# A change to a kernel

A Trainium2 kernel in Tile. Each change is traced through the code before it is run; then its result is given, and at the end why.

## The reference

~~~python
import math
import jax, jax.numpy as jnp
from jax import lax
import numpy as np
D_MODEL = 1024
BATCH = 1
SEQ = 1024
DEPTH = 1
S5_WIDTH = D_MODEL // 2
S5_GROUP = 16
S5_GROUPS = S5_WIDTH // S5_GROUP
S5_STATE = 64
ATTN_HEADS = 8
HEAD_DIM = 64
ATTN_WIDTH = ATTN_HEADS * HEAD_DIM
Q_BLOCK = 128
FFN_HIDDEN = int(math.ceil(8 * D_MODEL / 3 / 256)) * 256
N_ADA = 6
RMS_EPS = 1e-6
IN_SIZES = (S5_WIDTH, ATTN_WIDTH, ATTN_WIDTH, ATTN_WIDTH, D_MODEL, D_MODEL)
IN_SPLITS = tuple(int(s) for s in np.cumsum(IN_SIZES)[:-1])
IN_WIDTH = int(sum(IN_SIZES))
kernel_name = "hybrid_s5_stickbreaking_adaln_block"
def rmsnorm(x, g):
    xf = x.astype(jnp.float32)
    xf = xf * lax.rsqrt(jnp.mean(xf * xf, axis=-1, keepdims=True) + RMS_EPS)
    return (xf * g.astype(jnp.float32)).astype(x.dtype)
def modulate(h, shift, scale):
    return h * (1.0 + scale) + shift
def _linear_recurrence(e1, e2):
    a1, b1 = e1
    a2, b2 = e2
    return a2 * a1, a2 * b1 + b2
def s5_branch(u, lam_re, lam_im, log_dt, b_re, b_im, c_re, c_im, d_skip, w_glu, b_glu):
    bsz, seq, _ = u.shape
    uf = u.astype(jnp.float32).reshape(bsz, seq, S5_GROUPS, S5_GROUP)
    lam = lax.complex(lam_re.astype(jnp.float32), lam_im.astype(jnp.float32))
    dt = jnp.exp(log_dt.astype(jnp.float32))[:, None]
    lam_bar = jnp.exp(lam * dt)
    b = lax.complex(b_re.astype(jnp.float32), b_im.astype(jnp.float32))
    b_bar = ((lam_bar - 1.0) / lam)[..., None] * b
    bu = jnp.einsum('btgi,gpi->btgp', uf.astype(jnp.complex64), b_bar)
    a = jnp.broadcast_to(lam_bar, bu.shape)
    _, states = lax.associative_scan(_linear_recurrence, (a, bu), axis=1)
    cmat = lax.complex(c_re.astype(jnp.float32), c_im.astype(jnp.float32))
    y = jnp.einsum('btgp,gip->btgi', states, cmat).real + d_skip.astype(jnp.float32) * uf
    y = jax.nn.gelu(y.reshape(bsz, seq, S5_WIDTH))
    y = y * jax.nn.sigmoid(y @ w_glu.astype(jnp.float32) + b_glu.astype(jnp.float32))
    return y.astype(u.dtype)
def stick_breaking_attention(q, k, v):
    bsz, seq, _ = q.shape
    n_blocks = seq // Q_BLOCK
    scale = 1.0 / math.sqrt(HEAD_DIM)
    qh = q.astype(jnp.float32).reshape(bsz, n_blocks, Q_BLOCK, ATTN_HEADS, HEAD_DIM)
    qh = qh.transpose(1, 0, 3, 2, 4)
    kh = k.astype(jnp.float32).reshape(bsz, seq, ATTN_HEADS, HEAD_DIM).transpose(0, 2, 1, 3)
    vh = v.astype(jnp.float32).reshape(bsz, seq, ATTN_HEADS, HEAD_DIM).transpose(0, 2, 1, 3)
    starts = jnp.arange(n_blocks, dtype=jnp.int32) * Q_BLOCK
    key_pos = jnp.arange(seq, dtype=jnp.int32)[None, :]
    def one_block(args):
        qb, t0 = args
        z = jnp.einsum('bhqd,bhkd->bhqk', qb, kh) * scale
        q_pos = t0 + jnp.arange(Q_BLOCK, dtype=jnp.int32)[:, None]
        mask = key_pos < q_pos
        log_not = jnp.where(mask, jax.nn.log_sigmoid(-z), 0.0)
        suffix = lax.cumsum(log_not, axis=3, reverse=True) - log_not
        weights = jnp.where(mask, jnp.exp(jax.nn.log_sigmoid(z) + suffix), 0.0)
        return jnp.einsum('bhqk,bhkd->bhqd', weights, vh)
    out = lax.map(one_block, (qh, starts))
    out = out.transpose(1, 0, 3, 2, 4).reshape(bsz, seq, ATTN_WIDTH)
    return out.astype(q.dtype)
def setup_inputs(seed: int = 0) -> dict:
    key = jax.random.key(seed)
    ks = jax.random.split(key, 26)
    f32 = jnp.float32
    D, L, G, P, GS = D_MODEL, DEPTH, S5_GROUPS, S5_STATE, S5_GROUP
    def nrm(k, shape, s):
        return jax.random.normal(k, shape, f32) * s
    return {
        "x": nrm(ks[0], (BATCH, SEQ, D), 1.0),
        "c": nrm(ks[1], (BATCH, D), 1.0),
        "w_ada": nrm(ks[2], (L, D, N_ADA * D), 0.1 * D ** -0.5),
        "b_ada": nrm(ks[3], (L, N_ADA * D), 0.1),
        "norm1_g": 1.0 + nrm(ks[4], (L, D), 0.01),
        "w_in": nrm(ks[5], (L, D, IN_WIDTH), D ** -0.5),
        "lam_re": -0.5 + nrm(ks[6], (L, G, P), 0.01),
        "lam_im": jnp.pi * jnp.arange(P, dtype=f32)[None, None, :] + nrm(ks[7], (L, G, P), 0.01),
        "log_dt": jax.random.uniform(ks[8], (L, G), f32, math.log(1e-3), math.log(1e-1)),
        "b_re": nrm(ks[9], (L, G, P, GS), (2.0 * GS) ** -0.5),
        "b_im": nrm(ks[10], (L, G, P, GS), (2.0 * GS) ** -0.5),
        "c_re": nrm(ks[11], (L, G, GS, P), (2.0 * P) ** -0.5),
        "c_im": nrm(ks[12], (L, G, GS, P), (2.0 * P) ** -0.5),
        "d_skip": nrm(ks[13], (L, G, GS), 1.0),
        "w_glu": nrm(ks[14], (L, S5_WIDTH, S5_WIDTH), S5_WIDTH ** -0.5),
        "b_glu": nrm(ks[15], (L, S5_WIDTH), 0.02),
        "w_a": nrm(ks[16], (L, S5_WIDTH, D), S5_WIDTH ** -0.5),
        "w_b": nrm(ks[17], (L, ATTN_WIDTH, D), ATTN_WIDTH ** -0.5),
        "w_o": nrm(ks[18], (L, D, D), D ** -0.5),
        "norm2_g": 1.0 + nrm(ks[19], (L, D), 0.01),
        "w_ffn_gate": nrm(ks[20], (L, D, FFN_HIDDEN), D ** -0.5),
        "w_ffn_up": nrm(ks[21], (L, D, FFN_HIDDEN), D ** -0.5),
        "w_ffn_down": nrm(ks[22], (L, FFN_HIDDEN, D), FFN_HIDDEN ** -0.5),
        "norm_f_g": 1.0 + nrm(ks[23], (D,), 0.01),
    }
def reference(x, c, w_ada, b_ada, norm1_g, w_in, lam_re, lam_im, log_dt, b_re, b_im, c_re, c_im,
              d_skip, w_glu, b_glu, w_a, w_b, w_o, norm2_g, w_ffn_gate, w_ffn_up, w_ffn_down, norm_f_g):
    cond = jax.nn.silu(c)
    for l in range(DEPTH):
        mod = (cond @ w_ada[l] + b_ada[l])[:, None, :]
        sh1, sc1, g1, sh2, sc2, g2 = jnp.split(mod, N_ADA, axis=-1)
        h = modulate(rmsnorm(x, norm1_g[l]), sh1, sc1)
        proj = h @ w_in[l]
        u, q, k, v, gate_a, gate_b = jnp.split(proj, IN_SPLITS, axis=-1)
        y_a = s5_branch(u, lam_re[l], lam_im[l], log_dt[l], b_re[l], b_im[l], c_re[l], c_im[l],
                        d_skip[l], w_glu[l], b_glu[l]) @ w_a[l]
        y_b = stick_breaking_attention(q, k, v) @ w_b[l]
        merged = (jax.nn.sigmoid(gate_a) * y_a + jax.nn.sigmoid(gate_b) * y_b) @ w_o[l]
        x = x + g1 * merged
        h = modulate(rmsnorm(x, norm2_g[l]), sh2, sc2)
        ffn = (jax.nn.silu(h @ w_ffn_gate[l]) * (h @ w_ffn_up[l])) @ w_ffn_down[l]
        x = x + g2 * ffn
    return rmsnorm(x, norm_f_g)
_drawn_inputs = setup_inputs
def setup_inputs(seed=0):
    import zlib
    import numpy as np
    out = dict(_drawn_inputs(seed))
    spreads = {}
    factors = {'norm1_g': 8.0,
     'lam_re': 64.0,
     'lam_im': 64.0,
     'log_dt': 64.0,
     'b_re': 64.0,
     'b_im': 64.0,
     'c_re': 64.0,
     'c_im': 64.0,
     'd_skip': 2.8,
     'w_glu': 8.0,
     'b_glu': 64.0,
     'norm2_g': 32.291,
     'norm_f_g': 32.829}
    for name, (base, spread) in spreads.items():
        noise = np.random.default_rng([zlib.crc32(name.encode()), seed]).standard_normal(out[name].shape)
        drawn = base * np.exp(spread * noise) if base else spread * noise
        out[name] = __import__('jax').numpy.asarray(drawn.astype(out[name].dtype))
    for name, factor in factors.items():
        out[name] = (out[name] * factor).astype(out[name].dtype)
    return out
~~~

## The kernel

This version passes the check below. Parts that the changes do not touch are left out, as marked.

~~~python
import math
from contextlib import ExitStack
import concourse.bass as bass
import concourse.tile as tile
from concourse import mybir
from concourse._compat import with_exitstack
from concourse.masks import make_identity
F32 = mybir.dt.float32
F32R = mybir.dt.float32r
I32 = mybir.dt.int32
AF = mybir.ActivationFunctionType
ALU = mybir.AluOpType
PSUM = bass.MemoryType.PSUM
# ... lines 14 to 22 left out
class S5:
    def __init__(self, tc, pool, work, psum, ident, lam_reT, lam_imT, log_dtT, b_re, b_im, c_re, c_im, d_skip):
        self.tc, self.nc = tc, tc.nc
        self.pool, self.work, self.psum, self.ident = pool, work, psum, ident
        self.params(lam_reT, lam_imT, log_dtT, b_re, b_im, c_re, c_im, d_skip)
    def small(self, name):
        return self.pool.tile([128, 16], F32, name=name)
# ... lines 30 to 59 left out
    def params(self, lre, lim, ldt, b_re, b_im, c_re, c_im, d_skip):
# ... lines 61 to 67 left out
        dt, ar, th, n, r = (tmp() for _ in range(5))
# ... lines 69 to 172 left out
        ps = self.psum.tile([128, 512], F32, name="s5a")
        nc.tensor.transpose(ps[0:16, 0:32], dsk, self.ident[0:32, 0:32])
        nc.vector.tensor_copy(self.dT, ps[0:16, 0:32])
    def tables(self, m):
# ... lines 177 to 180 left out
        tc_ = work.tile([128, 4, 128], F32, name="tc", bufs=2)
        tn = work.tile([128, 4, 128], F32, name="tn", bufs=2)
        p1 = work.tile([128, 4, 64], F32, name="p1", bufs=1)
        p2 = work.tile([128, 4, 64], F32, name="p2", bufs=1)
# ... lines 185 to 198 left out
        for n in (1, 2, 4):
            src, dst = slice(8 - n, 8), slice(8 - 2 * n, 8 - n)
            sh = [128, 4, n, 16]
            self.cmul(gp, er[:, :, dst], ei[:, :, dst], er[:, :, src], ei[:, :, src],
# ... lines 203 to 206 left out
        for k, e in ((0, er), (1, ei)):
            ps = self.psum.tile([128, 512], F32, name="s5a")
            for r in range(4):
                nc.tensor.transpose(ps[:, 128 * r:128 * r + 128], e[:, r].rearrange("p j i -> p (j i)"), self.ident)
            nc.scalar.copy(inj[:, k].rearrange("p r q -> p (r q)"), ps)
# ... lines 212 to 224 left out
        rt = work.tile([16, 8, 128], F32, name="rt", bufs=1)
        bst = self.bst.rearrange("p r g i -> p (r g) i")
        for h in range(2):
            ps = self.psum.tile([128, 512], F32, name="s5a")
# ... lines 229 to 232 left out
            nc.scalar.copy(rt[:, 4 * h:4 * h + 4].rearrange("p g q -> p (g q)"), ps[0:16])
        dd = work.tile([16, 8, 16], F32, name="dd", bufs=1)
# ... lines 235 to 237 left out
        v.tensor_tensor(rt[:, :, 0:16], rt[:, :, 0:16], dd, ALU.add)
        tz = work.tile([128, 8, 128], F32, name="tz")
        gp.memset(tz, 0.0)
        for j in range(8):
            eng = nc.sync if j % 2 else nc.scalar
            eng.dma_start(out=tz[16 * j:16 * j + 16, :, 16 * j:128], in_=rt[:, :, 0:128 - 16 * j])
        return tc_, tn, inj, o, tz
    def run(self, m, tabs, u_src, y_dst):
# ... lines 246 to 252 left out
        ps = []
        for k in range(2):
            p = self.psum.tile([128, 4, 128], F32, name=f"s5s{k}", bufs=1)
# ... lines 256 to 259 left out
            ps.append(p)
# ... lines 261 to 270 left out
        tt(gi, m1, m2, ALU.subtract)
# ... lines 272 to 284 left out
        self.last = gp(m4[:, :, a], gr[:, :, a], tn[:, :, a], ALU.mult)
        for g in range(2):
            q = slice(64 * g, 64 * g + 64)
            tt(h[0:64, :, g, b], m1[q, :, a], m2[q, :, a], ALU.subtract)
            tt(h[64:128, :, g, b], m3[q, :, a], m4[q, :, a], ALU.add)
        y = work.tile([128, 8, 128], F32, name="y")
        for hf in range(2):
            p = self.psum.tile([128, 512], F32, name="s5a")
            for q in range(4):
                g = 4 * hf + q
                pq = p[:, 128 * q:128 * q + 128]
                self.last_mm = nc.tensor.matmul(pq, lhsT=tz[:, g], rhs=u[:, g], start=True, stop=False)
                nc.tensor.matmul(pq, lhsT=o[:, g, 1:9].rearrange("p e i -> p (e i)"), rhs=h[:, g // 2, g % 2],
                                 start=False, stop=True)
            nc.scalar.copy(y[:, 4 * hf:4 * hf + 4].rearrange("p g c -> p (g c)"), p)
        for j in range(8):
            eng = nc.sync if j % 2 else nc.scalar
            eng.dma_start(out=y_dst.rearrange("(g i) j c -> j i g c", i=16)[j], in_=y[16 * j:16 * j + 16])
# ... lines 303 to 308 stand in the diff
WEB, WRB, OSB, ZDVE, SPOOL, HD = (2, 2, 2, (), (0, 1, 2, 3, 4, 5, 6, 7), (0, 4))
PINS = (0, 10, 24, 32, 40, 48, 55, 60)
PRODUCTS = ((0, 0), (0, 1), (1, 0))
class Turns:
    def __init__(self, *pools):
        self.pools, self.n = pools, 0
    def tile(self, shape, dtype, name):
        self.n += 1
        pool, tag = self.pools[self.n % len(self.pools)]
        return pool.tile(shape, dtype, name=tag)
class Block:
    def __init__(self, tc, ins, out):
        self.tc, self.nc = tc, tc.nc
        self.i, self.out = ins, out
        self.turn = self.turn2 = self.turn3 = self.turn4 = 0
    def pool(self, name, bufs=1, space=None, side="left"):
        if space is None:
            return self.tc.tile_pool(name=name, bufs=bufs, side=side)
        return self.tc.tile_pool(name=name, bufs=bufs, space=space)
    def weight(self, src, scale=None, lo_eng=None, hi_eng=None, first=None, ring=None):
        nc = self.nc
        if ring is None:
            ring = self.wring[self.turn % len(self.wring)]
            self.turn += 1
        pool, tag = ring
        if tag == "wx":
            st = self.wring[0][0].tile([P, 1024], F32, name="ws", bufs=2)
        else:
            st = pool.tile([P, 1024], F32, name=tag + "s", bufs=2 if tag == "w" else 1)
        h = pool.tile([P, 1024], F32R, name=tag + "h")
        l = pool.tile([P, 1024], F32R, name=tag + "l")
        ld = nc.sync.dma_start(out=st.rearrange("p (a b) -> p a b", b=src.shape[-1]) if len(src.shape) == 3 else st, in_=src)
        if first is not None:
            self.after(ld, first)
        if scale is not None:
            sv = st.rearrange("p (a b) -> p a b", b=src.shape[-1]) if len(src.shape) == 3 else st
            nc.gpsimd.tensor_tensor(sv, sv, scale, ALU.mult)
        if hi_eng is None:
            nc.scalar.copy(h, st)
        else:
            hi_eng.tensor_scalar(h, st, 1.0, 0.0, ALU.mult, ALU.add)
        (lo_eng or nc.vector).tensor_tensor(l, st, h.bitcast(F32), ALU.subtract)
        return h, l
    def rstd(self, pool, ss, n):
# ... lines 353 to 356 left out
        nc.vector.tensor_scalar(v, ss, 1.0 / 1024.0, 1e-6, ALU.mult, ALU.add)
        self.after(nc.scalar.activation(y, v, AF.Ln), self.fence)
        nc.scalar.activation(y, y, AF.Exp, scale=-0.5)
# ... lines 360 to 363 left out
        return y
    def after(self, ins, first):
        self.tc.add_manual_dep(ins.ins, first.ins.name, mybir.DependencyInfo(mybir.DependencyClass.NoSync, mybir.DependencyReason.DATA),
                               reason="order")
    def exp_ln(self, first=None):
        ins = self.tc.keep_in_program_order(self.nc.scalar.preload_act_table_set("natural_log_exp_and_others"))
        if first is not None:
            self.after(ins, first)
# ... lines 372 to 377 stand in the diff
        nc.gpsimd.memset(mask, 0.0)
        nc.gpsimd.affine_select(out=mask, in_=mask, compare_op=ALU.is_gt, fill=MASKED, base=0,
# ... lines 380 to 402 stand in the diff
        x_v = i["x"].rearrange("o (t p) d -> p (o t) d", p=P)
# ... lines 404 to 456 stand in the diff
        n = kts * 3
        j = 0
        for k in range(kts):
            for a, b in PRODUCTS:
                self.nc.tensor.matmul(ps, lhsT=w[a][:, k], rhs=act[h][:, b, k], start=(j == 0), stop=(j == n - 1))
# ... lines 462 to 482 stand in the diff
                for k in range(KT):
                    for a, b in PRODUCTS:
                        nc.tensor.matmul(ps[:, 0:256], lhsT=self.hT[t // 4][:, a, k, P * (t % 4):P * (t % 4) + P],
                                         rhs=ws[k // 4][b][:, k % 4], start=(j == 0), stop=(j == 23))
# ... lines 487 to 493 stand in the diff
        nc = self.nc
        w = self.w3(self.weight(self.in_cols(2048 + 1024 * g + P * m), first=first, ring=ring, hi_eng=(HG & 1) and g and nc.gpsimd or None, lo_eng=(HG & 2) and g and nc.gpsimd or None))
        for h in range(2):
            ps = (mm or self.mm).tile([P, 512], F32, name="mm")
            self.project(ps, w, h, self.hT)
            st = gp.tile([P, 512], F32, name="gst")
            if h:
                nc.vector.tensor_copy(st, ps)
            else:
                nc.scalar.copy(st, ps)
            nc.sync.dma_start(out=self.gD[g, P * m:P * m + P, 512 * h:512 * h + 512], in_=st)
    def qk_proj(self, hp, qp, kp, first):
        nc = self.nc
        q = [qp.tile([P, 1024], F32R, name="q") for _ in range(2)]
        k = [kp.tile([P, 2, 1024], F32R, name="k") for _ in range(2)]
        A, B = slice(0, 64), slice(64, 128)
        wq = self.w3(self.weight(self.in_cols(512 + P * hp), first=first, lo_eng=nc.gpsimd, hi_eng=HQ and nc.gpsimd, ring=self.wring[0]))
        for h in range(2):
            ps = self.mm.tile([P, 512], F32, name="mm")
            self.project(ps, wq, h, self.hT)
            s = slice(512 * h, 512 * h + 512)
            for t, a, b in ((q[0], A, B), (q[1], B, A)):
                nc.scalar.activation(t[a, s], ps[a], AF.Copy, scale=0.125)
                nc.vector.scalar_tensor_tensor(t[b, s], ps[a], 0.125, t[a, s].bitcast(F32), ALU.mult, ALU.subtract)
        wk = self.w3(self.weight(self.in_cols(1024 + P * hp), first=first, lo_eng=nc.gpsimd, hi_eng=HQ and nc.gpsimd, ring=self.wring[0]))
        for h in range(2):
            ps = self.mm.tile([P, 512], F32, name="mm")
            self.project(ps, wk, h, self.hT)
            s = slice(512 * h, 512 * h + 512)
            nc.scalar.copy(k[0][:, 0, s], ps)
            nc.vector.tensor_tensor(k[0][:, 1, s], ps, k[0][:, 0, s].bitcast(F32), ALU.subtract)
            for t, a, b in ((k[1], A, B), (k[1], B, B), (k[0], B, A)):
                nc.sync.dma_start(out=t[a, :, s].bitcast(F32), in_=k[0][b, :, s].bitcast(F32))
        return q, k
    def scores(self, q, k, i, work):
# ... lines 529 to 531 left out
        for c in reversed(range(0, n, 512)):
# ... lines 533 to 536 left out
            a = work.tile([P, 512], F32, name="wa", bufs=8)[:, 0:e - c]
            s = work.tile([P, 512], F32, name="we", bufs=WEB)[:, 0:e - c]
            r = work.tile([P, 512], F32, name="wr", bufs=WRB)[:, 0:e - c]
# ... lines 540 to 543 left out
            if f:
# ... lines 545 to 547 left out
                else:
                    nc.scalar.copy(a[:, 0:f], z[:, 0:f])
            nc.vector.tensor_scalar(s.bitcast(I32), a.bitcast(I32), 0x7FFFFFFF, None, ALU.bitwise_and)
            nc.vector.tensor_scalar(r, a, 0.0, None, ALU.max)
            nc.scalar.activation(s, s, AF.Exp, scale=-1.0)
            nc.scalar.activation(s, s, AF.Ln, bias=1.0)
# ... lines 554 to 556 left out
            (nc.gpsimd if self.turn3 % 8 in SPOOL else nc.vector).tensor_tensor(a, a, r, ALU.subtract)
# ... lines 558 to 560 left out
    def head(self, hd, q, k, V, work, wt, keep=None):
        nc = self.nc
        for I in range(4):
            w = []
            for j in range(2):
                w.append(self.scores(q, k, 2 * I + j, work))
                self.marks.append(self.z_mm)
            av = self.avp.tile([P, 512], F32, name="av")[:, 0:256]
            nk = 2 * I + 2
            for kb in range(0, nk, 2):
                ps = self.wtp.tile([P, 2, 2, P], F32, name="wtp")
                last = kb + 2 == nk
                for d in range(2):
                    c = P * ((kb + d) % 4)
                    for j in range(2):
                        if last and d == 1 and j == 0:
# ... lines 577 to 580 left out
                parts = [(0, slice(0, 2)), (1, slice(1, 2))] if last else [(slice(0, 2), slice(0, 2))]
                self.turn4 += 1
                for d, j in parts:
                    if self.turn4 % 8 in HD:
                        nc.vector.tensor_copy(h[:, d, j], ps[:, d, j])
                    else:
                        nc.scalar.copy(h[:, d, j], ps[:, d, j])
                    nc.vector.tensor_tensor(l[:, d, j], ps[:, d, j], h[:, d, j].bitcast(F32), ALU.subtract)
                order = [(0, h), (1, h), (1, l), (0, l)] if last else [(0, h), (0, l), (1, h), (1, l)]
                for n, (d, x) in enumerate(order):
                    j = slice(1, 2) if last and d else slice(0, 2)
                    nc.tensor.matmul(av[:, P * j.start:256], lhsT=V[:, kb + d, hd % 2], rhs=x[:, d, j].rearrange("p j q -> p (j q)"),
                                     start=(kb == 0 and n == 0), stop=(last and n == 3))
# ... lines 594 to 596 left out
            os = work.tile([P, 2, 256], F32, name="os", bufs=OSB)[b]
            o = os[:, 1]
            nc.scalar.copy(o, av[a])
            nc.vector.tensor_tensor(o, av[b], o, ALU.add)
            if keep is None:
                hi, lo = os[:, 0].bitcast(F32R), o.bitcast(F32R)
            else:
                hi, lo = (keep[b, t, 256 * I:256 * I + 256] for t in range(2))
            nc.gpsimd.tensor_scalar(hi, o, 1.0, 0.0, ALU.mult, ALU.add)
            nc.gpsimd.tensor_tensor(lo, o, hi.bitcast(F32), ALU.subtract)
            if keep is None:
                nc.sync.dma_start(out=self.oD[64 * hd:64 * hd + 64, :, 256 * I:256 * I + 256], in_=os)
# ... lines 609 to 623 stand in the diff
        c = 2048 + 512 * n
        t = tp.tile([P, 1024], F32, name=tags[0])
        nc.sync.dma_start(out=t.rearrange("p (a b) -> p a b", a=2), in_=self.aD[:, n:n + 2])
        nc.sync.dma_start(out=row, in_=self.i["b_ada"][0, c:c + 1024].partition_broadcast(P))
        for j in range(2):
            js = slice(512 * j, 512 * j + 512)
            ps = pp.tile([P, 512], F32, name=tags[1])
            nc.tensor.matmul(ps, lhsT=self.ones, rhs=t[:, js], start=True, stop=True)
            nc.vector.tensor_tensor(row[:, js], ps, row[:, js], ALU.add)
    def ada_cols(self, const, tp, pp):
        nc = self.nc
        ps = pp.tile([P, 512], F32, name="pa")
        for a in range(2):
            t = tp.tile([P, 1024], F32, name="ac")
            nc.sync.dma_start(out=t.rearrange("p (a b) -> p a b", a=2), in_=self.aD[:, 2 + 2 * a:4 + 2 * a])
            for k in range(KT):
                nc.tensor.matmul(ps[:, 8 * a + k:8 * a + k + 1], lhsT=t[:, P * k:P * k + P], rhs=self.ones[:, 0:1], start=True, stop=True)
        self.mod2 = const.tile([P, 16], F32, name="mod2")
        self.G2 = const.tile([P, KT], F32, name="G2")
        nc.vector.tensor_tensor(self.mod2, ps[:, 0:16], self.cols[:, 88:104], ALU.add)
        nc.vector.scalar_tensor_tensor(self.G2, self.mod2[:, 8:16], 1.0, self.cols[:, 56:64], ALU.add, ALU.mult)
    def split(self, hi, lo, src, eng=None):
        self.nc.scalar.copy(hi, src)
        (eng or self.nc.vector).tensor_tensor(lo, src, hi.bitcast(F32), ALU.subtract)
    def glu(self, yp_, y2p, tp):
# ... lines 649 to 651 left out
        for m in range(4):
            yv = y[:, m].rearrange("p (c j) -> p j c", j=8)
            for j in (0, 4):
                raw = yp_.tile([P, 4, P], F32, name="raw", bufs=2)
# ... lines 656 to 659 left out
        src = i["w_glu"][0].rearrange("(k p) n -> p k n", p=P)
        for c in range(2):
            w = self.w3(self.weight(src[:, :, 256 * c:256 * c + 256]), 256)
            for m in (2 * c, 2 * c + 1):
                wm = [t[:, :, P * (m % 2):P * (m % 2) + P] for t in w]
                for h in range(2):
                    s = slice(512 * h, 512 * h + 512)
                    ps = self.mm.tile([P, 512], F32, name="mm")
                    self.project(ps, wm, h, self.halves(yp), 4)
                    sg = tp.tile([P, 512], F32, name="sg", bufs=3)
                    self.sig = nc.scalar.activation(sg, ps, AF.Sigmoid, bias=self.cols[:, 112 + m:113 + m])
# ... lines 671 to 674 left out
    def branch_a(self, y2p, tp):
        nc, i = self.nc, self.i
        src = i["w_a"][0].rearrange("(k p) n -> p k n", p=P)
        for c in range(4):
            w = self.w3(self.weight(src[:, :, 256 * c:256 * c + 256]), 256)
            for m in (2 * c, 2 * c + 1):
                for h in range(2):
                    s = slice(512 * h, 512 * h + 512)
                    gt = tp.tile([P, 512], F32, name="sg", bufs=3)
                    nc.sync.dma_start(out=gt, in_=self.gD[0, P * m:P * m + P, s])
                    self.after(nc.scalar.activation(gt, gt, AF.Sigmoid), self.sig)
                    ps = self.mm.tile([P, 512], F32, name="mm")
# ... lines 687 to 689 left out
    def branch_b(self, ops, const, tp, pa, g1):
        nc, i = self.nc, self.i
        mg = [self.PA.tile([P, 2, KT, 512], F32R, name="pa"), self.PB.tile([P, 2, KT, 512], F32R, name="pb")]
        src = i["w_b"][0].rearrange("(k p) n -> p k n", p=P)
        ws = [self.w3(self.weight(src[:, :, 0:256]), 256)]
        for c in range(4):
            if c == 1:
                self.ada_row(g1, 0, tp, pa, ("ac", "pa"))
            if c == 2:
                self.ada_cols(const, tp, pa)
            if c < 3:
                ws.append(self.w3(self.weight(src[:, :, 256 * c + 256:256 * c + 512]), 256))
            w = ws[c]
            for m in (2 * c, 2 * c + 1):
                wm = [t[:, :, P * (m % 2):P * (m % 2) + P] for t in w]
                for h in range(2):
                    s = slice(512 * h, 512 * h + 512)
                    gt = tp.tile([P, 512], F32, name="gb", bufs=6)
                    nc.sync.dma_start(out=gt, in_=self.gD[1, P * m:P * m + P, s])
                    ma = tp.tile([P, 512], F32, name="ma", bufs=6)
                    nc.sync.dma_start(out=ma, in_=self.nD[P * m:P * m + P, s])
                    self.after(nc.scalar.activation(gt, gt, AF.Sigmoid), self.last_exp)
# ... lines 712 to 721 left out
    def attend_out(self, mg, x1, g1, const, tp, pp, tpp):
        nc, i = self.nc, self.i
        mod, G = self.mod2, self.G2
        x_v = i["x"].rearrange("o (t p) d -> p (o t) d", p=P)
        src = i["w_o"][0].rearrange("(k p) n -> p k n", p=P)
        h2, xhs = [], []
        for c in range(2):
            cs = slice(512 * c, 512 * c + 512)
            gc = g1[:, cs].unsqueeze(1).broadcast_to([P, 2, 512])
            ws = [self.w3(self.weight(src[:, 2 * a:2 * a + 2, cs], scale=gc), 512) for a in range(4)]
            for t in range(KT if c == 0 else 0):
                nc.sync.dma_start(out=x1[:, t], in_=x_v[:, t])
            for t in range(KT):
                ps = pp.tile([P, 512], F32, name="wo")
                j = 0
                for k in range(KT):
                    for a, b in PRODUCTS:
                        nc.tensor.matmul(ps, lhsT=mg[t // 4][:, a, k, P * (t % 4):P * (t % 4) + P], rhs=ws[k // 2][b][:, k % 2],
# ... lines 740 to 744 left out
                if t % 4 == 0:
                    h2.append((self.PC, self.PA)[t // 4].tile([P, 2, KT, 512], F32R, name="pa"))
                xh = tp.tile([P, 1024], F32, name="xh", bufs=XHB)
                xhs.append(xh)
                ss = const.tile([P, 1], F32, name="ss2", bufs=2)
                nc.scalar.activation(xh, x1[:, t], AF.Square, accum_out=ss)
                r = self.rstd(const, ss, 1)
                nc.scalar.mul(xh, x1[:, t], r)
                if t % 2 == 0:
                    continue
                for k in range(0, KT, 2):
# ... lines 756 to 760 left out
                    for kk in range(2):
                        hi, lo = (h2[-1][:, j, k + kk, s] for j in range(2))
                        G_, m_ = G[:, k + kk:k + kk + 1], mod[:, k + kk:k + kk + 1]
                        if kk < HFN:
                            f = tp.tile([P, 256], F32, name="hf", bufs=HFB)
                            nc.vector.tensor_scalar(f, q[:, kk], G_, m_, ALU.mult, ALU.add)
                            nc.scalar.activation(hi, q[:, kk], AF.Identity, bias=m_, scale=G_)
                            nc.gpsimd.tensor_tensor(lo, f, hi.bitcast(F32), ALU.subtract)
                        else:
                            nc.vector.tensor_scalar(q[:, kk], q[:, kk], G_, m_, ALU.mult, ALU.add)
                            nc.scalar.copy(hi, q[:, kk])
                            nc.vector.tensor_tensor(lo, q[:, kk], hi.bitcast(F32), ALU.subtract)
        return h2
    def ffn(self, h2, x1, const, hp, tp, gp, dp):
        nc, i = self.nc, self.i
        g2 = self.rp.tile([P, 1024], F32, name="row")
        self.ada_row(g2, 6, tp, dp, ("ft", "dn"))
        gf = tp.tile([P, 1024], F32, name="gf", bufs=1)
# ... lines 779 to 782 left out
        def gate_up(ch):
            hid = hp.tile([P, 2, 2, 1024], F32R, name="hid")
            for j in range(2):
                m = 2 * ch + j
                ms = slice(P * m, P * m + P)
                a = self.w3(self.weight(wg[:, :, ms]))
                b = self.w3(self.weight(wu[:, :, ms]))
                for h in range(2):
# ... lines 791 to 795 left out
                    t = tp.tile([P, 1024], F32, name="ft")[:, 0:512]
                    self.silu = nc.scalar.activation(t, pg, AF.Silu)
# ... lines 798 to 800 left out
        def down(chs, hids):
            ws = [(hid, j, self.weight(wd[2 * ch + j], scale=g2)) for ch, hid in zip(chs, hids) for j in range(2)]
            for t in range(KT):
                ts = slice(P * t, P * t + P)
                for c in range(2):
# ... lines 806 to 808 left out
                    for hid, j, w in ws:
                        for a, b in PRODUCTS:
                            nc.tensor.matmul(ps, lhsT=hid[:, a, j, ts], rhs=w[b][:, cs], start=(n == 0), stop=(n == 3 * len(ws) - 1))
                            n += 1
                    nc.vector.tensor_tensor(x1[:, t, cs], ps, x1[:, t, cs], ALU.add)
                if chs[-1] == NC - 1:
                    if t == 0:
                        self.exp_ln(self.silu)
                    o = tp.tile([P, 1024], F32, name="ft")
                    ss = const.tile([P, 1], F32, name="ss3", bufs=2)
                    nc.scalar.activation(o, x1[:, t], AF.Square, accum_out=ss)
                    r = self.rstd(const, ss, 1)
# ... lines 821 to 823 left out
        for ch in range(NC):
            hids.append(gate_up(ch))
# ... lines 826 to 828 left out
    def run(self):
        tc, nc, i = self.tc, self.nc, self.i
        with ExitStack() as es:
            dram = es.enter_context(tc.tile_pool(name="dram", bufs=1, space=bass.MemoryType.DRAM))
# ... lines 833 to 839 left out
            const = es.enter_context(self.pool("const"))
# ... lines 841 to 845 left out
            self.PB = pb.enter_context(self.pool("pb"))
            with ExitStack() as s1:
                mm = s1.enter_context(self.pool("mm", 1, PSUM))
                mg_ = s1.enter_context(self.pool("mg", 1, PSUM))
                self.mm = Turns((mm, "mm"), (mg_, "mm"))
                self.consts(const)
                gps = ExitStack()
                gp = gps.enter_context(self.pool("g", 2, side="right"))
# ... lines 854 to 878 stand in the diff
                            self.pool("wtp", 2, PSUM) as self.wtp, self.pool("avp", 1, PSUM) as self.avp:
                        self.marks = []
                        self.mm = mm
                        ops = [None] * 4
                        for hp in range(4):
# ... lines 884 to 890 stand in the diff
                                ops[3] = (keep[:, 0], keep[:, 1])
                            for a in range(2):
                                self.head(2 * hp + a, q[a], k[a], V, work, wt, keep if hp == 3 else None)
                                if hp == 3 and a == 0:
                                    for m in range(3):
                                        if m < 2:
                                            t = kp.tile([P, 2, 1024], F32R, name="k")
                                            ops[m] = (t[:, 0], t[:, 1])
                                        else:
                                            ops[m] = tuple(qp.tile([P, 1024], F32R, name="q") for _ in range(2))
                                        for j in range(2):
                                            ld = nc.sync.dma_start(out=ops[m][j].bitcast(F32), in_=self.oD[P * m:P * m + P, j])
                                            self.after(ld, self.marks[-4])
                        for m in range(KT):
                            self.gate(1, m, gp, self.marks[PINS[m]] if m else None, (wg, "wg"), mg_)
                    gps.close()
                    self.rp = es.enter_context(self.pool("row", 1, side="right"))
                    g1 = self.rp.tile([P, 1024], F32, name="row")
                    tp = s3.enter_context(self.pool("mt", 2))
                    pa = s3.enter_context(self.pool("pa", 6, PSUM))
                    mg = self.branch_b(ops, const, tp, pa, g1)
            with ExitStack() as s4:
                xp = s4.enter_context(self.pool("x1", 1, side="right"))
                x1 = xp.tile([P, KT, 1024], F32, name="x1")
                self.PC = s4.enter_context(self.pool("pc", 1, side="right"))
                wx = s4.enter_context(self.pool("wx", WXB, side="right"))
                self.wring = [(wp, "w"), (wp, "w"), (wg, "wg"), (wx, "wx"), (wx, "wx"), (wx, "wx")][:3 + WXB]
                self.turn = 0
                self.exp_ln()
                gup = s4.enter_context(self.pool("gu", GUB, PSUM))
                with self.pool("ot", 2, side="right") as tp, self.pool("wop", WOB, PSUM) as pp, self.pool("tq", TQB, PSUM) as tpp:
                    h2 = self.attend_out(mg, x1, g1, const, tp, pp, tpp)
                pb.close()
                hp = s4.enter_context(self.pool("hid", 2))
                tp = s4.enter_context(self.pool("ft", 2, side="right"))
                dp = s4.enter_context(self.pool("dn", 8 - GUB, PSUM))
                self.ffn(h2, x1, const, hp, tp, gup, dp)
def hybrid_block(tc, args, out):
    Block(tc, args, out).run()
_INS = ["x", "c", "w_ada", "b_ada", "norm1_g", "w_in", "lam_re", "lam_im", "log_dt", "b_re", "b_im", "c_re", "c_im",
        "d_skip", "w_glu", "b_glu", "w_a", "w_b", "w_o", "norm2_g", "w_ffn_gate", "w_ffn_up", "w_ffn_down", "norm_f_g"]
_OUTS = [((1, 1024, 1024), "float32")]
def kernel(**inputs):
# ... lines 934 to 945 left out
    for k, (shape, dtype) in enumerate(_OUTS):
        dt = _mybir.dt.from_np(_np.dtype(dtype))
        outs.append(nc.dram_tensor(f"out_{k}_dram", shape, dt, kind="ExternalOutput").ap())
# ... lines 949 to 953 left out
~~~

## The check

Each version is built for the chip and then run in the instruction-level simulator with its race detector on. The run must end, and the outputs must be finite and agree with the reference within bounds. A version can fail by a data race, a semaphore race, a deadlock, NaN or inf, wrong values, a read of memory that it has not written, or a refusal by the build. The simulator fills memory that was never written with NaN and refuses most reads of bytes that still belong to an earlier tile. Tile gives a tile its slot at its first write; tiles of one tag take their slots in the order in which the code first writes them, while other ready work may be reordered; a deadlock over slots is found when the kernel is built. The race detector takes semaphore waits and drains, with what follows from them, as order. Queue order serves between TensorE's matmuls and transposes, except in the row-tile case below; on another engine it does not order a compute instruction's write after an earlier compute instruction's read, whatever the distance. It also counts as data races, when nothing orders them, two engines on one PSUM bank and 32-partition quadrant, reads included; two matmuls from different row tiles of one tiling mode into one bank and quadrant; and two Pool instructions in which different Q7 cores both read or both write the same 16 partitions, the cores being counted from each operand's start partition. A wait on an engine's compute instruction covers its earlier compute instructions. Most reads of SBUF or PSUM bytes last written under another tensor's name are refused, padding included.

## Change 1, to the kernel above

~~~diff
--- before.py
+++ after.py
@@ -303,6 +303,10 @@
 P = 128
 KT = 8
 MASKED = -1.0e30
+AK, AP = (2, -2)
+GAB = 4
+QPIN = -16
+TPB, XH1, WAB = (2, 2, 3)
 XHB, HFN, HFB = (4, 1, 2)
 WXB, GUB, WOB, TQB = (2, 3, 2, 3)
 HQ, HG = (None, 3)
@@ -372,6 +376,10 @@
         self.fence = ins
     def consts(self, const):
         nc, i = self.nc, self.i
+        self.cond = const.tile([P, KT], F32, name="cond")
+        nc.sync.dma_start(out=self.cond, in_=i["c"].rearrange("o (p k) -> (o p) k", k=KT))
+        nc.scalar.activation(self.cond, self.cond, AF.Silu)
+        self.exp_ln()
         self.ident = const.tile([P, P], F32, name="ident")
         make_identity(nc, self.ident)
         mask = self.mask = const.tile([P, P], F32, name="mask")
@@ -380,23 +388,21 @@
                                 pattern=[[-1, P]], channel_multiplier=1)
         self.ones = const.tile([P, P], F32, name="ones")
         nc.vector.memset(self.ones, 1.0)
+    def small(self, const, pp):
+        nc, i = self.nc, self.i
         rows = const.tile([P, P], F32, name="rows")
         ld = const.tile([16, 2], F32, name="ld")
         nc.gpsimd.memset(rows, 0.0)
-        nc.scalar.dma_start(out=ld, in_=i["log_dt"].rearrange("o (a b) -> (o a) b", b=2))
+        for a, n, k in ((64, "b_ada", 48), (48, "norm1_g", 8), (56, "norm2_g", 8), (112, "b_glu", 4)):
+            nc.sync.dma_start(out=rows[a:a + k], in_=i[n].rearrange("o (k p) -> (o k) p", p=P))
+        nc.sync.dma_start(out=ld, in_=i["log_dt"].rearrange("o (a b) -> (o a) b", b=2))
         nc.vector.tensor_copy(rows[0:16].rearrange("p (a b) -> p a b", a=2), ld.unsqueeze(2).broadcast_to([16, 2, 64]))
-        nc.scalar.dma_start(out=rows[16:32], in_=i["lam_re"].rearrange("o (a b) p -> (o a) (b p)", b=2))
-        nc.scalar.dma_start(out=rows[32:48], in_=i["lam_im"].rearrange("o (a b) p -> (o a) (b p)", b=2))
-        for a, n, k in ((48, "norm1_g", 8), (56, "norm2_g", 8), (64, "b_ada", 48), (112, "b_glu", 4)):
-            nc.scalar.dma_start(out=rows[a:a + k], in_=i[n].rearrange("o (k p) -> (o k) p", p=P))
+        nc.sync.dma_start(out=rows[16:32], in_=i["lam_re"].rearrange("o (a b) p -> (o a) (b p)", b=2))
+        nc.sync.dma_start(out=rows[32:48], in_=i["lam_im"].rearrange("o (a b) p -> (o a) (b p)", b=2))
         self.cols = const.tile([P, P], F32, name="cols")
-        ps = self.mm.tile([P, 512], F32, name="mm")
+        ps = pp.tile([P, 512], F32, name="tp")
         nc.tensor.transpose(ps[:, 0:P], rows, self.ident)
         nc.vector.tensor_copy(self.cols, ps[:, 0:P])
-        self.cond = const.tile([P, KT], F32, name="cond")
-        nc.scalar.dma_start(out=self.cond, in_=i["c"].rearrange("o (p k) -> (o p) k", k=KT))
-        nc.scalar.activation(self.cond, self.cond, AF.Silu)
-        self.exp_ln()
     def start(self, const, up):
         nc, i = self.nc, self.i
         ss = const.tile([P, KT], F32, name="ss1")
@@ -404,53 +410,71 @@
         w_v = i["w_ada"].rearrange("o (p k) (s n) -> (o p) k s n", k=KT, n=1024)
         self.hT = [self.PA.tile([P, 2, KT, 512], F32R, name="pa"), self.PB.tile([P, 2, KT, 512], F32R, name="pb")]
         with self.pool("s0", 1, side="right") as sp, self.pool("s0a", 2, side="right") as ap, \
-                self.pool("s0p", 1, PSUM) as pp, self.pool("s0t", 1, PSUM) as tp, self.pool("s0m", 4, PSUM) as mp:
+                self.pool("s0p", 1, PSUM) as pp, self.pool("s0t", TPB, PSUM) as tp, self.pool("s0m", 5 - TPB, PSUM) as mp:
             x = sp.tile([P, KT, 1024], F32, name="x")
             xT = sp.tile([P, KT, 1024], F32, name="xT")
-            for t in range(KT):
-                nc.sync.dma_start(out=x[:, t], in_=x_v[:, t])
             ps = pp.tile([P, 2, KT], F32, name="adap")
             mod = const.tile([P, 2, KT], F32, name="mod1")
             G = const.tile([P, KT], F32, name="G1")
-            ws = []
-            for t in range(KT):
-                nc.scalar.activation(xT[:, t], x[:, t], AF.Square, accum_out=ss[:, t:t + 1])
-            for h in range(2):
+            ws, chain = [], []
+            def half(h):
                 r = self.rstd(const, ss[:, 4 * h:4 * h + 4], 4)
                 for t in range(4):
-                    xt = x[:, 4 * h + t]
-                    if t % 2:
-                        nc.gpsimd.tensor_scalar(xt, xt, r[:, t:t + 1], 0.0, ALU.mult, ALU.add)
+                    xt, rt = x[:, 4 * h + t], r[:, t:t + 1]
+                    if t == 0:
+                        nc.scalar.mul(xt, xt, rt)
+                    elif t == 1:
+                        nc.gpsimd.tensor_scalar(xt, xt, rt, 0.0, ALU.mult, ALU.add)
                     else:
-                        nc.scalar.mul(xt, xt, r[:, t:t + 1])
+                        nc.vector.tensor_scalar(xt, xt, rt, None, ALU.mult)
                 for k in range(KT):
                     q = tp.tile([P, 512], F32, name="tp")
                     for t in range(4):
                         nc.tensor.transpose(q[:, P * t:P * t + P], x[:, 4 * h + t, P * k:P * k + P], self.ident)
                     nc.scalar.copy(xT[:, k, 512 * h:512 * h + 512], q)
-            for k in range(KT):
-                w = ap.tile([P, KT, 2, P], F32, name="wa")
+            def load(h):
+                for t in range(4 * h, 4 * h + 4):
+                    nc.sync.dma_start(out=x[:, t], in_=x_v[:, t])
+                    nc.scalar.activation(xT[:, t], x[:, t], AF.Square, accum_out=ss[:, t:t + 1])
+            def ada(k):
+                w = ap.tile([P, KT, 2, P], F32, name="wa", bufs=WAB)
                 for q in range(2):
-                    nc.sync.dma_start(out=w[:, :, q], in_=w_v[:, :, q, P * k:P * k + P])
+                    self.last_ada = nc.sync.dma_start(out=w[:, :, q], in_=w_v[:, :, q, P * k:P * k + P])
                 if k < 3:
                     ws.append(self.u_weight(k))
                 acc = ap.tile([P, 2, P], F32, name="acc")
-                nc.vector.tensor_scalar(acc, w[:, 0], self.cond[:, 0:1], None, ALU.mult)
+                ins = nc.vector.tensor_scalar(acc, w[:, 0], self.cond[:, 0:1], None, ALU.mult)
+                if chain:
+                    self.after(ins, chain[-1])
                 for j in range(1, KT):
-                    nc.vector.scalar_tensor_tensor(acc, w[:, j], self.cond[:, j:j + 1], acc, ALU.mult, ALU.add)
+                    ins = nc.vector.scalar_tensor_tensor(acc, w[:, j], self.cond[:, j:j + 1], acc, ALU.mult, ALU.add)
+                chain.append(ins)
                 for q in range(2):
                     nc.tensor.matmul(ps[:, q, k:k + 1], lhsT=acc[:, q], rhs=self.ones[:, 0:1], start=True, stop=True)
                 b = self.cols[:, 64:80].rearrange("p (q k) -> p q k", q=2)
                 nc.vector.tensor_tensor(mod[:, :, k], ps[:, :, k], b[:, :, k], ALU.add)
                 nc.vector.scalar_tensor_tensor(G[:, k:k + 1], mod[:, 1, k:k + 1], 1.0, self.cols[:, 48 + k:49 + k], ALU.add, ALU.mult)
-                for h in range(2):
-                    t = self.hT[h]
-                    xk = xT[:, k, 512 * h:512 * h + 512]
-                    nc.scalar.activation(t[:, 0, k], xk, AF.Identity, bias=mod[:, 0, k:k + 1], scale=G[:, k:k + 1])
-                    nc.vector.tensor_scalar(xk, xk, G[:, k:k + 1], mod[:, 0, k:k + 1], ALU.mult, ALU.add)
-                    nc.gpsimd.tensor_tensor(t[:, 1, k], xk, t[:, 0, k].bitcast(F32), ALU.subtract)
+            def modulate(k, h):
+                t = self.hT[h]
+                xk = xT[:, k, 512 * h:512 * h + 512]
+                nc.scalar.activation(t[:, 0, k], xk, AF.Identity, bias=mod[:, 0, k:k + 1], scale=G[:, k:k + 1])
+                nc.vector.tensor_scalar(xk, xk, G[:, k:k + 1], mod[:, 0, k:k + 1], ALU.mult, ALU.add)
+                nc.gpsimd.tensor_tensor(t[:, 1, k], xk, t[:, 0, k].bitcast(F32), ALU.subtract)
+            load(0)
+            self.small(const, tp)
+            half(0)
+            for k in range(KT):
+                ada(k)
+                modulate(k, 0)
+                if k == XH1:
+                    load(1)
+                    half(1)
+                    for j in range(XH1):
+                        modulate(j, 1)
+                if k >= XH1:
+                    modulate(k, 1)
             for m in range(4):
-                self.u_proj(m, ws[m] if m < 3 else self.u_weight(m), [self.mm, mp, mp, self.mm][m], up)
+                self.u_proj(m, ws[m] if m < 3 else self.u_weight(m, self.last_ada), ((self.mm, self.mm), (mp, mp), (mp, mp), (self.mm, self.mm))[m], up)
     def in_cols(self, c0):
         return self.i["w_in"][0].rearrange("(k p) n -> p k n", p=P)[:, :, c0:c0 + P]
     def project(self, ps, w, h, act, kts=KT):
@@ -462,21 +486,22 @@
                 j += 1
     def w3(self, w, n=P):
         return [t.rearrange("p (k n) -> p k n", n=n) for t in w]
-    def u_weight(self, m):
-        return self.w3(self.weight(self.in_cols(P * m)))
-    def u_proj(self, m, w, pp, sp):
+    def u_weight(self, m, first=None):
+        return self.w3(self.weight(self.in_cols(P * m), first=first, lo_eng=self.nc.gpsimd))
+    def u_proj(self, m, w, pps, sp):
         nc = self.nc
         us = sp.tile([P, 8, P], F32, name="us")
         for h in range(2):
-            ps = pp.tile([P, 512], F32, name="mm")
+            ps = pps[h].tile([P, 512], F32, name="mm")
             self.project(ps, w, h, self.hT)
-            nc.scalar.copy(us[:, :, 64 * h:64 * h + 64], ps.rearrange("p (c j) -> p j c", j=8))
+            self.upin = nc.scalar.copy(us[:, :, 64 * h:64 * h + 64], ps.rearrange("p (c j) -> p j c", j=8))
         nc.sync.dma_start(out=self.uD[P * m:P * m + P], in_=us)
     def v_proj(self, vp):
+        self.vpins = []
         nc = self.nc
         src = self.i["w_in"][0].rearrange("(k p) n -> p k n", p=P)
         for c in range(2):
-            ws = [self.w3(self.weight(src[:, 4 * a:4 * a + 4, 1536 + 256 * c:1792 + 256 * c]), 256) for a in range(2)]
+            ws = [self.w3(self.weight(src[:, 4 * a:4 * a + 4, 1536 + 256 * c:1792 + 256 * c], first=self.last_ada), 256) for a in range(2)]
             for t in range(KT):
                 ps = self.mm.tile([P, 512], F32, name="mm")
                 j = 0
@@ -487,7 +512,7 @@
                         j += 1
                 pv = ps[:, 0:256].rearrange("p (h d) -> p h d", d=64)
                 v = vp.tile([P, 4, P], F32R, name="vst")
-                nc.scalar.copy(v[:, :, 0:64], pv)
+                self.vpins.append(nc.scalar.copy(v[:, :, 0:64], pv))
                 nc.vector.tensor_tensor(v[:, :, 64:128], pv, v[:, :, 0:64].bitcast(F32), ALU.subtract)
                 nc.sync.dma_start(out=self.vD[P * t:P * t + P, 4 * c:4 * c + 4], in_=v.bitcast(F32))
     def gate(self, g, m, gp, first=None, ring=None, mm=None):
@@ -609,15 +634,17 @@
     def ada_rest(self, ap, first):
         nc, i = self.nc, self.i
         w_v = i["w_ada"].rearrange("o (p k) n -> (o p) k n", k=KT)
-        for n in (4, 5, 6, 7, 8, 9, 10, 11):
-            acc = ap.tile([P, 512], F32, name="acc", bufs=1)
-            for k in range(KT):
-                w = ap.tile([P, 512], F32, name="aw", bufs=2)
-                self.after(nc.sync.dma_start(out=w, in_=w_v[:, k, 512 * n:512 * n + 512]), first)
-                if k == 0:
-                    nc.vector.tensor_scalar(acc, w, self.cond[:, k:k + 1], None, ALU.mult)
-                else:
-                    nc.vector.scalar_tensor_tensor(acc, w, self.cond[:, k:k + 1], acc, ALU.mult, ALU.add)
+        for n in range(4, 12):
+            acc = ap.tile([P, 512], F32, name="acc", bufs=2)
+            for k in range(0, KT, AK):
+                w = ap.tile([P, AK, 512], F32, name="aw", bufs=2)
+                self.after(nc.sync.dma_start(out=w, in_=w_v[:, k:k + AK, 512 * n:512 * n + 512]), first)
+                for j in range(AK):
+                    cj = self.cond[:, k + j:k + j + 1]
+                    if k + j == 0:
+                        nc.vector.tensor_scalar(acc, w[:, j], cj, None, ALU.mult)
+                    else:
+                        nc.vector.scalar_tensor_tensor(acc, w[:, j], cj, acc, ALU.mult, ALU.add)
             nc.sync.dma_start(out=self.aD[:, n - 4], in_=acc)
     def ada_row(self, row, n, tp, pp, tags):
         nc = self.nc
@@ -854,25 +881,30 @@
                 with self.pool("us", 2, side="right") as up:
                     self.start(const, up)
                     with self.pool("s5", 1, side="right") as pool, self.pool("s5w", 1, side="right") as work, \
-                            self.pool("vs", 2, side="right") as vp, self.pool("s5p", 2, PSUM) as psum:
+                            self.pool("vs", 2, side="right") as vp, self.pool("ar", 1, side="right") as ap, self.pool("s5p", 2, PSUM) as psum:
                         s5 = S5(tc, pool, work, psum, self.ident, self.cols[:, 16:32], self.cols[:, 32:48], self.cols[:, 0:16],
                                 *(i[n] for n in ("b_re", "b_im", "c_re", "c_im", "d_skip")))
+                        lasts = []
                         for m in range(4):
                             s5.run(m, s5.tables(m), self.uD[P * m:P * m + P], self.yD[P * m:P * m + P])
+                            lasts.append(s5.last)
                         self.v_proj(vp)
                         for m in range(KT):
                             self.gate(0, m, gp, s5.last_mm if m >= 6 else None)
+                        self.ada_rest(ap, lasts[AP] if 4 > AP >= 0 else self.last_ada if AP == -1 else self.upin if AP == -2 else self.vpins[AP - 4])
                 with ExitStack() as s3:
-                    with self.pool("ar", 1, side="right") as ap, self.pool("ta", 2, side="right") as tp, \
-                            self.pool("y2", 1, side="right") as y2:
+                    with self.pool("ta", 2, side="right") as tp, \
+                            self.pool("y2", 1, side="right") as y2, self.pool("ga", GAB, PSUM) as ga, self.pool("qx", 6 - GAB, PSUM) as qx:
                         y2p = y2.tile([P, 2, 4, 1024], F32R, name="y2p")
+                        self.mm = Turns((ga, "ga"))
                         with self.pool("y", 1, side="right") as yp:
                             self.glu(yp, y2p, tp)
                         kp = s3.enter_context(self.pool("k", 4))
                         qp = s3.enter_context(self.pool("q", 4))
+                        self.mm = Turns((mm, "mm"), *[(qx, "qx")] * (6 - GAB))
                         qk = [self.qk_proj(0, qp, kp, None)]
+                        self.mm = Turns((ga, "ga"))
                         self.branch_a(y2p, tp)
-                        self.ada_rest(ap, s5.last)
                     self.exp_ln()
                     vp = s3.enter_context(self.pool("v", 2))
                     with self.pool("work", 1) as work, self.pool("wt", 2) as wt, self.pool("zp", 3, PSUM) as self.zp, \
@@ -884,7 +916,7 @@
                             V = vp.tile([P, KT, 2, P], F32R, name="V")
                             nc.sync.dma_start(out=V.bitcast(F32), in_=self.vD.rearrange("(t p) h d -> p t h d", p=P)[:, :, 2 * hp:2 * hp + 2])
                             if hp:
-                                qk.append(self.qk_proj(hp, qp, kp, self.marks[-16]))
+                                qk.append(self.qk_proj(hp, qp, kp, self.marks[QPIN]))
                             q, k = qk[hp]
                             if hp == 3:
                                 keep = vp.tile([P, 2, 1024], F32R, name="V")
~~~

### Trace

1. The diff, hunk by hunk.
 - Constants: AK=2, AP=-2, GAB=4, QPIN=-16, TPB=2, XH1=2, WAB=3.
 - `consts`: `cond` load, Silu and `exp_ln` move to the front.
 - New `Block.small`: `rows`, `ld`, `cols`, loads moved to `nc.sync`, transpose into PSUM tag "tp".
 - `start`: split into `half`, `load`, `ada`, `modulate`; touches `x`, `xT`, `ss`, tags "wa" (3), "acc" (2), "tp" (2), "mm" in s0m (3), `hT`.
 - `u_weight` gains `first` and a gpsimd `lo_eng`; `u_proj` takes a pair of pools; `upin`, `vpins`, `last_ada` are recorded.
 - `ada_rest`: "aw" is [P,2,512], "acc" has two slots; it moves into the S5 phase.
 - `run`: PSUM pools "ga" (4) and "qx" (2); `self.mm` is redirected; QPIN replaces the literal -16.

2. `consts` and `small`. `cond` is loaded by a sync DMA, then Silu writes it in place, then `self.exp_ln()` sets `self.fence`. `rstd` uses `self.fence` in `half`, which runs later. `rows` receives memset 0.0, then rows 0:16 by the vector copy and 16:32, 32:48, 48:56, 56:64, 64:112, 112:116 by DMAs. Rows 116:128 stay zero from the memset. `cols` is written before `ada` reads `cols[:, 64:80]`, because `self.small(const, tp)` precedes the loop. `Block.small` does not collide with `S5.small`: the classes differ. No unwritten read here.

3. PSUM banks in `start`. "mm" and "mg" take 2, "s0p" 1, "s0t" TPB=2, "s0m" 5-2=3: total 8, which is the number of banks. `small` takes one "tp" slot, freed after `tensor_copy(self.cols, ...)`. The pair argument of `u_proj` is indexed `pps[h]` with h in 0, 1, and `Turns.tile` accepts `name`. Closed.

4. `load(0)` and `half(0)`. `load(0)` covers t=0..3: a DMA writes `x[:, t]`, and Square writes all 1024 columns of `xT[:, t]` as scratch and `ss[:, t]` as the sum. `half(0)` takes `ss[:, 0:4]`, scales x tiles 0..3 (ACT for t=0, Pool for t=1, DVE for t=2 and 3), and for k=0..7 transposes 4 blocks into q and copies to `xT[:, k, 0:512]`. The scratch in `xT[:, 0:4]` is overwritten in columns 0:512. Columns 512:1024 are not read before `half(1)`. After this, `xT[:, 0..7, 0:512]` holds the transposed, normalised first 512 tokens for all eight channel blocks. The DVE form with second scalar None is legal: `tensor_scalar(acc, w[:, 0], ..., None, ALU.mult)` has the same form.

5. The loop, first trips. k=0: `ada(0)`, `modulate(0, 0)` reads `xT[:, 0, 0:512]`, good data. k=1 is alike. k=2: `ada(2)`, `modulate(2, 0)`, then `if k == XH1:` is true and `load(1)` runs.

6. Question: does the scratch of `load(1)` land on live data? It covers t=4..7 and executes `nc.scalar.activation(xT[:, t], x[:, t], AF.Square, accum_out=ss[:, t:t + 1])`. The output is `xT[:, 4]` through `xT[:, 7]`, each [P, 1024], hence columns 0:512 as well. Those columns hold the transposed first-half data of channel blocks 4..7 from `half(0)`. Their only consumer is `modulate(k, 0)` for k=4..7, and it has not been traced at k=2. The data is lost.

7. Is it rewritten before the read? `half(1)` writes `xT[:, k, 512 * h:512 * h + 512]` with h=1, so columns 512:1024 only. Nothing printed writes columns 0:512 again. At k=3, `modulate(3, 0)` reads row 3, which `load(1)` leaves alone: good. At k=4, `modulate(4, 0)` reads `xT[:, 4, 0:512]`, now x squared of tokens 512+p, channels 0:512, untransposed. Rows 5, 6 and 7 hold the squares of the tokens of t=5, 6 and 7. At k=7 the same holds.

8. Could scheduling rescue it? Tile tracks RAW, WAR and WAW in traced order, so the Square waits for the copy of `half(0)` that wrote those bytes and `modulate(4, 0)` waits for the Square. The wrong order is enforced on every schedule. There is no race and no unwritten read: the bytes belong to the same tensor `xT` and are written, so neither NaN fill nor the stale-tile refusal applies.

9. Effect. `hT[0][:, :, 4:8]` becomes G*x²+shift rather than G*xhat+shift: half of the contraction for the first 512 tokens. All of u, q, k, v and both gates use it, and the merged branch feeds the output. The sum in `ss` is still right, so `rstd` is unaffected. Values stay finite: squares of unit normals are some tens at most, scaled by G of order 8, and the scores use `AF.Exp, scale=-1.0` on an absolute value. The damage is a finite error of the order of the signal.

10. `ada` chain. `chain[-1]` is a DVE instruction and the follower is DVE: an edge backwards in the program, no cycle. "acc" has 2 slots, released by the two matmuls. "wa" has 3 slots, released by the DVE accumulation. `last_ada` is the last wa load, set at k=7, and `u_weight(3, self.last_ada)` comes after it. No slot cycle.

11. `ada_rest`. AP=-2 selects `self.upin`, set in `u_proj`. For k in 0,2,4,6 and j in 0,1 the first product at k+j=0 writes `acc` and the rest accumulate, eight terms. The slice `w_v[:, k:k + AK, 512 * n:...]` matches [P,2,512]. `aD[:, n - 4]` covers 0..7 as before, read later by `ada_row` and `ada_cols`.

12. PSUM after S5: mm 1, mg 1, ga 4, qx 2 = 8; both new pools close before zp 3, wtp 2, avp 1 open. QPIN equals the old -16. Closed.

13. SBUF in `start`, in KiB: x and xT 64, PA and PB 64, wa 24, acc 2, us 8, gst 4, that is 166. The bufs of the "w" and "wg" pools and the rest of `const` are in left-out lines. With two w slots and one wg slot the rings add 36, giving 202, plus a few for `const`, against about 208 usable. The exact total cannot be formed. The S5 phase gains 4 + 8 = 12, and its total is also hidden. A refusal is possible but not shown.

14. Weighing. The certain fault is the Square scratch of `load(1)` over `xT[:, 4:8, 0:512]`, which `modulate(4..7, 0)` still needs. It occurs on every schedule and is finite. The space question is the only thing that could come earlier, and no printed line establishes it. The forecast is that the version builds, runs to the end and disagrees with the reference.

Verdict before the run: it gives wrong values (chance of passing: 3 in 100).

### Result

The version gave wrong values.

~~~text
output 0 (1, 1024, 1024): relative error 8.396e-01 (under 2e-2 is asked for); farthest at (0, 479, 903): -279.6685791015625 for 129.14230346679688
~~~

## Trying a fix

Steps 6 and 7 found this fault. The message's relative error 8.396e-01, finite and far above 2e-2, is what they lead to, and its farthest element (0, 479, 903) is token 479, inside the first 512 tokens whose `xT[:, 4:8, 0:512]` was lost.

~~~diff
--- before.py
+++ after.py
@@ -436,5 +436,6 @@
                 for t in range(4 * h, 4 * h + 4):
                     nc.sync.dma_start(out=x[:, t], in_=x_v[:, t])
-                    nc.scalar.activation(xT[:, t], x[:, t], AF.Square, accum_out=ss[:, t:t + 1])
+                    sq = self.hT[1][:, h, 2 * (t % 4):2 * (t % 4) + 2].rearrange("p k n -> p (k n)")
+                    nc.scalar.activation(sq, x[:, t], AF.Square, accum_out=ss[:, t:t + 1])
             def ada(k):
                 w = ap.tile([P, KT, 2, P], F32, name="wa", bufs=WAB)
~~~

Each Square now fills two adjacent 512-column rows of `hT[1]`, plane `h`. Before the first `modulate(j, 1)` nothing there is live, and both `load` calls precede it; the modulations later overwrite all sixteen rows. `xT[:, 4:8, 0:512]` therefore survives. No space is added. The new risk is the F32R type of the scratch output beside an fp32 `accum_out`; the sum should remain accurate. A second hidden value fault is possible but none is seen. Chance of passing: 88 in 100.

The patched version passed the check.

The run confirms that the reference bound is met once the Squares write to `hT[1]`; it ran in the simulator, not on a chip. The patch cures the fault: `xT` holds no Square output any more, and the modulations of half 1 rewrite all sixteen scratch rows. No part of the change is given up. By the code, calling `load(1)` before `half(0)` would also cure it, at the price of the late load (not run).

## Why change 1 failed

The deciding rule comes from the code: scratch may not cover data with a reader still to come. Before the change, all eight Squares stood ahead of the first transposed write to `xT`, so the same scratch in `xT` was harmless. Tile keeps the program's own data order, so a chip would compute the same wrong values (not run).

The trace in hindsight. The forecast was right, and steps 6 and 7 decided it. One sentence is too wide: step 7 says that nothing printed writes columns 0:512 again, but `modulate(k, 0)` itself writes `xk` in place with its `tensor_scalar`. That write only transforms the data already lost, so the conclusion stands. The sums recount: 166 KiB in step 13, 202 with the assumed rings, 12 KiB of growth in the S5 phase, and 8 PSUM banks in steps 3 and 12. Step 13 rested on left-out lines for its ring slots and `const`; the result settles that doubt, since the version built and ran to the end. It also bears out the expectation of finite values in step 9 and of no slot cycle in step 10. The patched version passed, so the check finds no second fault behind the first.

To carry over. When an instruction with a throwaway output is moved, as the load and its statistics were here, list every byte that this output writes, and check which of those bytes earlier code has filled and later code still reads.
